# Slot tags and allocation order in a two-layer SSD, neighbourhood-attention and mLSTM encoder: the gate-row scratch of the mLSTM layer and the SSD norm vector's load

A Trainium2 kernel in Tile, reviewed for correctness before it was run.

## The reference

~~~python
import math
import jax, jax.numpy as jnp
from jax import lax
import numpy as np
D_MODEL = 1024
BATCH = 1
SEQ = 256
DEPTH = 2
GRID_W = 64
N_EVEN = (DEPTH + 1) // 2
N_ODD = DEPTH // 2
D_FF = 4 * D_MODEL
NORM_EPS = 1e-6
SSD_HEAD_DIM = 64
SSD_WIDTH = D_MODEL
SSD_HEADS = SSD_WIDTH // SSD_HEAD_DIM
SSD_GROUPS = 2
SSD_STATE = 128
SSD_CONV = 5
SSD_CHUNK = 128
SSD_CONV_CH = SSD_WIDTH + 2 * SSD_GROUPS * SSD_STATE
NA_HEAD_DIM = 64
NA_WIDTH = D_MODEL
NA_HEADS = NA_WIDTH // NA_HEAD_DIM
NA_KH_MAX = 8
NA_KW = 16
AB_IN = SSD_WIDTH + SSD_CONV_CH + 2 * SSD_HEADS + 3 * NA_WIDTH
AB_MIX = SSD_WIDTH + NA_WIDTH
ML_HEADS = 8
ML_DV = 2 * D_MODEL // ML_HEADS
ML_DK = ML_DV // 2
ML_CHUNK = 128
ML_WIDTH = ML_HEADS * ML_DV
ML_QK = ML_HEADS * ML_DK
ML_IN = 2 * ML_QK + 2 * ML_WIDTH + 4 * ML_HEADS
kernel_name = "hybrid_ssd_natten_mlstm_encoder"
def rmsnorm(x, g):
    xf = x.astype(jnp.float32)
    y = xf * lax.rsqrt(jnp.mean(xf * xf, axis=-1, keepdims=True) + NORM_EPS)
    return (y * g.astype(jnp.float32)).astype(x.dtype)
def modulate(h, shift, scale):
    return h * (1 + scale[:, None, :]) + shift[:, None, :]
def centred_dwconv(u, w, b):
    pad = w.shape[0] // 2
    out = lax.conv_general_dilated(u, w[:, None, :].astype(u.dtype), window_strides=(1,),
                                   padding=[(pad, pad)], dimension_numbers=('NWC', 'WIO', 'NWC'),
                                   feature_group_count=u.shape[-1])
    return out + b
def segsum(a):
    T = a.shape[-1]
    cs = jnp.cumsum(a, axis=-1)
    diff = cs[..., :, None] - cs[..., None, :]
    mask = jnp.tril(jnp.ones((T, T), dtype=bool))
    return jnp.where(mask, diff, -jnp.inf)
def ssd_scan(xh, dt, a, bm, cm):
    Bsz, L, H, P = xh.shape
    G, N = bm.shape[-2:]
    R = H // G
    T = SSD_CHUNK
    nc = L // T
    X = (xh * dt[..., None]).reshape(Bsz, nc, T, G, R, P)
    adt = (dt * a).reshape(Bsz, nc, T, G, R).transpose(0, 3, 4, 1, 2)
    Bc = bm.reshape(Bsz, nc, T, G, N)
    Cc = cm.reshape(Bsz, nc, T, G, N)
    a_cs = jnp.cumsum(adt, axis=-1)
    Lmat = jnp.exp(segsum(adt))
    cb = jnp.einsum('bctgn,bcsgn->bgcts', Cc, Bc)
    y_diag = jnp.einsum('bgrcts,bcsgrp->bctgrp', cb[:, :, None] * Lmat, X)
    decay_states = jnp.exp(a_cs[..., -1:] - a_cs)
    states = jnp.einsum('bctgn,bgrct,bctgrp->bcgrpn', Bc, decay_states, X)
    states = jnp.concatenate([jnp.zeros_like(states[:, :1]), states], axis=1)
    chunk_decay = jnp.exp(segsum(jnp.pad(a_cs[..., -1], ((0, 0), (0, 0), (0, 0), (1, 0)))))
    new_states = jnp.einsum('bgrzc,bcgrpn->bzgrpn', chunk_decay, states)
    states = new_states[:, :-1]
    y_off = jnp.einsum('bctgn,bcgrpn,bgrct->bctgrp', Cc, states, jnp.exp(a_cs))
    return (y_diag + y_off).reshape(Bsz, L, H, P)
def ssd_branch(z, xbc, dt_raw, conv_w, conv_b, dt_bias, a_log, d_skip, norm_g):
    f32 = jnp.float32
    xbc = jax.nn.silu(centred_dwconv(xbc, conv_w, conv_b)).astype(f32)
    xs, bm, cm = jnp.split(xbc, [SSD_WIDTH, SSD_WIDTH + SSD_GROUPS * SSD_STATE], axis=-1)
    Bsz, L, _ = xs.shape
    xh = xs.reshape(Bsz, L, SSD_HEADS, SSD_HEAD_DIM)
    bm = bm.reshape(Bsz, L, SSD_GROUPS, SSD_STATE)
    cm = cm.reshape(Bsz, L, SSD_GROUPS, SSD_STATE)
    dt = jax.nn.softplus(dt_raw.astype(f32).reshape(Bsz, L, 2, SSD_HEADS) + dt_bias.astype(f32))
    a = -jnp.exp(a_log.astype(f32))
    y_f = ssd_scan(xh, dt[:, :, 0], a[0], bm, cm)
    fl = lambda t: jnp.flip(t, axis=1)
    y_b = fl(ssd_scan(fl(xh), fl(dt[:, :, 1]), a[1], fl(bm), fl(cm)))
    y = y_f + y_b + d_skip.astype(f32)[:, None] * xh
    y = y.reshape(Bsz, L, SSD_WIDTH)
    return rmsnorm(y * jax.nn.silu(z.astype(f32)), norm_g)
def na_branch(qkv, rpb):
    Bsz, L, _ = qkv.shape
    rows = L // GRID_W
    kh = min(NA_KH_MAX, rows)
    q, k, v = jnp.split(qkv.astype(jnp.float32), 3, axis=-1)
    grid = lambda t: t.reshape(Bsz, rows, GRID_W, NA_HEADS, NA_HEAD_DIM)
    q = grid(q) * (NA_HEAD_DIM ** -0.5)
    k = grid(k)
    v = grid(v)
    r_idx = np.arange(rows)
    row_start = np.clip(r_idx - kh // 2, 0, rows - kh)
    c_idx = np.arange(GRID_W)
    col_start = np.clip(c_idx - NA_KW // 2, 0, GRID_W - NA_KW)
    col_keys = col_start[:, None] + np.arange(NA_KW)[None, :]
    row_off = row_start[:, None] + np.arange(kh)[None, :] - r_idx[:, None] + NA_KH_MAX - 1
    col_off = col_keys - c_idx[:, None] + NA_KW - 1
    rpb = rpb.astype(jnp.float32)
    def one_row(args):
        q_r, rs, ro = args
        k_band = lax.dynamic_slice_in_dim(k, rs, kh, axis=1)
        v_band = lax.dynamic_slice_in_dim(v, rs, kh, axis=1)
        k_win = jnp.take(k_band, col_keys, axis=2)
        v_win = jnp.take(v_band, col_keys, axis=2)
        bias = rpb[:, ro[:, None, None], col_off[None, :, :]]
        s = jnp.einsum('bwhd,biwjhd->bhwij', q_r, k_win) + bias.transpose(0, 2, 1, 3)[None]
        p = jax.nn.softmax(s.reshape(Bsz, NA_HEADS, GRID_W, kh * NA_KW), axis=-1).reshape(s.shape)
        return jnp.einsum('bhwij,biwjhd->bwhd', p, v_win)
    out = lax.map(one_row, (q.transpose(1, 0, 2, 3, 4),
                            jnp.asarray(row_start, jnp.int32), jnp.asarray(row_off, jnp.int32)))
    return out.transpose(1, 0, 2, 3, 4).reshape(Bsz, L, NA_WIDTH)
def mlstm_chunkwise(q, k, v, i_pre, f_pre):
    Bsz, H, L, DK = q.shape
    DV = v.shape[-1]
    T = ML_CHUNK
    nc = L // T
    q = q.reshape(Bsz, H, nc, T, DK)
    k = k.reshape(Bsz, H, nc, T, DK)
    v = v.reshape(Bsz, H, nc, T, DV)
    ig = i_pre.reshape(Bsz, H, nc, T)
    b = jnp.cumsum(jax.nn.log_sigmoid(f_pre).reshape(Bsz, H, nc, T), axis=-1)
    g = b[..., -1]
    a = g[..., None] - b + ig
    m_loc = jnp.max(a, axis=-1)
    w = jnp.exp(a - m_loc[..., None])
    S_loc = jnp.einsum('bhct,bhctk,bhctv->bhckv', w, k, v)
    n_loc = jnp.einsum('bhct,bhctk->bhck', w, k)
    def step(carry, inp):
        C, n, m = carry
        S_c, n_c, m_c, g_c = inp
        m_new = jnp.maximum(g_c + m, m_c)
        s_old = jnp.exp(g_c + m - m_new)
        s_new = jnp.exp(m_c - m_new)
        C_new = s_old[..., None, None] * C + s_new[..., None, None] * S_c
        n_new = s_old[..., None] * n + s_new[..., None] * n_c
        return (C_new, n_new, m_new), (C, n, m)
    init = (jnp.zeros((Bsz, H, DK, DV), jnp.float32), jnp.zeros((Bsz, H, DK), jnp.float32),
            jnp.zeros((Bsz, H), jnp.float32))
    mv = lambda t: jnp.moveaxis(t, 2, 0)
    _, (C_prev, n_prev, m_prev) = lax.scan(step, init, (mv(S_loc), mv(n_loc), mv(m_loc), mv(g)))
    C_prev = jnp.moveaxis(C_prev, 0, 2)
    n_prev = jnp.moveaxis(n_prev, 0, 2)
    m_prev = jnp.moveaxis(m_prev, 0, 2)
    mask = jnp.tril(jnp.ones((T, T), dtype=bool))
    Dm = jnp.where(mask, b[..., :, None] - b[..., None, :] + ig[..., None, :], -jnp.inf)
    m_inter = b + m_prev[..., None]
    m_t = jnp.maximum(m_inter, jnp.max(Dm, axis=-1))
    sc = jnp.einsum('bhctk,bhcsk->bhcts', q, k) * jnp.exp(Dm - m_t[..., None])
    inter_scale = jnp.exp(m_inter - m_t)
    num = jnp.einsum('bhcts,bhcsv->bhctv', sc, v) + inter_scale[..., None] * jnp.einsum('bhctk,bhckv->bhctv', q, C_prev)
    den = jnp.sum(sc, axis=-1) + inter_scale * jnp.einsum('bhctk,bhck->bhct', q, n_prev)
    h = num / jnp.maximum(jnp.abs(den), jnp.exp(-m_t))[..., None]
    return h.reshape(Bsz, H, L, DV)
def mlstm_branch(proj, gate_b, head_g):
    Bsz, L, _ = proj.shape
    q, k, v, o, gates = jnp.split(proj.astype(jnp.float32),
                                  [ML_QK, 2 * ML_QK, 2 * ML_QK + ML_WIDTH, 2 * ML_QK + 2 * ML_WIDTH], axis=-1)
    heads = lambda t, d: t.reshape(Bsz, L, ML_HEADS, d).transpose(0, 2, 1, 3)
    q = heads(q, ML_DK) * (ML_DK ** -0.5)
    k = heads(k, ML_DK)
    v = heads(v, ML_DV)
    gates = (gates.reshape(Bsz, L, 4, ML_HEADS) + gate_b.astype(jnp.float32)).transpose(0, 2, 3, 1)
    h_f = mlstm_chunkwise(q, k, v, gates[:, 0], gates[:, 1])
    fl = lambda t: jnp.flip(t, axis=2)
    h_b = fl(mlstm_chunkwise(fl(q), fl(k), fl(v), fl(gates[:, 2]), fl(gates[:, 3])))
    h = (h_f + h_b).transpose(0, 2, 1, 3)
    h = rmsnorm(h, head_g.reshape(ML_HEADS, ML_DV))
    return jax.nn.sigmoid(o) * h.reshape(Bsz, L, ML_WIDTH)
def ssd_na_mixer(h, w_in, conv_w, conv_b, dt_bias, a_log, d_skip, ssd_norm, rpb, w_out):
    proj = h @ w_in
    s1 = SSD_WIDTH
    s2 = s1 + SSD_CONV_CH
    s3 = s2 + 2 * SSD_HEADS
    z, xbc, dt_raw, qkv = jnp.split(proj, [s1, s2, s3], axis=-1)
    y_ssd = ssd_branch(z, xbc, dt_raw, conv_w, conv_b, dt_bias, a_log, d_skip, ssd_norm)
    y_na = na_branch(qkv, rpb)
    y = jnp.concatenate([y_ssd.astype(jnp.float32), y_na], axis=-1)
    return y.astype(h.dtype) @ w_out
def mlstm_mixer(h, w_in, gate_b, head_g, w_out):
    y = mlstm_branch(h @ w_in, gate_b, head_g)
    return y.astype(h.dtype) @ w_out
def setup_inputs(seed: int = 0) -> dict:
    key = jax.random.key(seed)
    ks = jax.random.split(key, 20)
    nrm = lambda k, shape, s: jax.random.normal(k, shape, jnp.float32) * s
    x = nrm(ks[0], (BATCH, SEQ, D_MODEL), 1.0)
    c = nrm(ks[1], (BATCH, D_MODEL), 1.0)
    ada_w = nrm(ks[2], (DEPTH, D_MODEL, 6 * D_MODEL), 0.5 * D_MODEL ** -0.5)
    ada_b = nrm(ks[3], (DEPTH, 6 * D_MODEL), 0.02)
    norm_g = 1.0 + nrm(ks[4], (DEPTH, 4, D_MODEL), 0.02)
    mlp_w1 = nrm(ks[5], (DEPTH, D_MODEL, D_FF), D_MODEL ** -0.5)
    mlp_w2 = nrm(ks[6], (DEPTH, D_FF, D_MODEL), D_FF ** -0.5)
    ab_w_in = nrm(ks[7], (N_EVEN, D_MODEL, AB_IN), D_MODEL ** -0.5)
    ab_conv_w = nrm(ks[8], (N_EVEN, SSD_CONV, SSD_CONV_CH), SSD_CONV ** -0.5)
    ab_conv_b = nrm(ks[9], (N_EVEN, SSD_CONV_CH), 0.02)
    dt0 = jnp.exp(jax.random.uniform(ks[10], (N_EVEN, 2, SSD_HEADS), jnp.float32,
                                     minval=math.log(1e-3), maxval=math.log(1e-1)))
    ab_dt_bias = dt0 + jnp.log(-jnp.expm1(-dt0))
    ab_a_log = jnp.log(jax.random.uniform(ks[11], (N_EVEN, 2, SSD_HEADS), jnp.float32, minval=1.0, maxval=16.0))
    ab_d_skip = 1.0 + nrm(ks[12], (N_EVEN, SSD_HEADS), 0.02)
    ab_ssd_norm = 1.0 + nrm(ks[13], (N_EVEN, SSD_WIDTH), 0.02)
    ab_rpb = nrm(ks[14], (N_EVEN, NA_HEADS, 2 * NA_KH_MAX - 1, 2 * NA_KW - 1), 0.1)
    ab_w_out = nrm(ks[15], (N_EVEN, AB_MIX, D_MODEL), AB_MIX ** -0.5)
    ml_w_in = nrm(ks[16], (N_ODD, D_MODEL, ML_IN), D_MODEL ** -0.5)
    gate_base = jnp.array([0.0, 4.0, 0.0, 4.0], jnp.float32)[None, :, None]
    ml_gate_b = gate_base + nrm(ks[17], (N_ODD, 4, ML_HEADS), 0.1)
    ml_head_norm = 1.0 + nrm(ks[18], (N_ODD, ML_WIDTH), 0.02)
    ml_w_out = nrm(ks[19], (N_ODD, ML_WIDTH, D_MODEL), ML_WIDTH ** -0.5)
    return {"x": x, "c": c, "ada_w": ada_w, "ada_b": ada_b, "norm_g": norm_g,
            "mlp_w1": mlp_w1, "mlp_w2": mlp_w2,
            "ab_w_in": ab_w_in, "ab_conv_w": ab_conv_w, "ab_conv_b": ab_conv_b,
            "ab_dt_bias": ab_dt_bias, "ab_a_log": ab_a_log, "ab_d_skip": ab_d_skip,
            "ab_ssd_norm": ab_ssd_norm, "ab_rpb": ab_rpb, "ab_w_out": ab_w_out,
            "ml_w_in": ml_w_in, "ml_gate_b": ml_gate_b, "ml_head_norm": ml_head_norm, "ml_w_out": ml_w_out}
def reference(x, c, ada_w, ada_b, norm_g, mlp_w1, mlp_w2,
              ab_w_in, ab_conv_w, ab_conv_b, ab_dt_bias, ab_a_log, ab_d_skip, ab_ssd_norm, ab_rpb, ab_w_out,
              ml_w_in, ml_gate_b, ml_head_norm, ml_w_out):
    cond = jax.nn.silu(c)
    for layer in range(DEPTH):
        mod = cond @ ada_w[layer] + ada_b[layer]
        sh1, sc1, g1, sh2, sc2, g2 = jnp.split(mod, 6, axis=-1)
        h = modulate(rmsnorm(x, norm_g[layer, 0]), sh1, sc1)
        if layer % 2 == 0:
            j = layer // 2
            mixed = ssd_na_mixer(h, ab_w_in[j], ab_conv_w[j], ab_conv_b[j], ab_dt_bias[j], ab_a_log[j],
                                 ab_d_skip[j], ab_ssd_norm[j], ab_rpb[j], ab_w_out[j])
        else:
            j = layer // 2
            mixed = mlstm_mixer(h, ml_w_in[j], ml_gate_b[j], ml_head_norm[j], ml_w_out[j])
        x = x + g1[:, None, :] * rmsnorm(mixed, norm_g[layer, 1])
        h = modulate(rmsnorm(x, norm_g[layer, 2]), sh2, sc2)
        u = jnp.square(jax.nn.relu(h @ mlp_w1[layer])) @ mlp_w2[layer]
        x = x + g2[:, None, :] * rmsnorm(u, norm_g[layer, 3])
    return x
_first_inputs = setup_inputs
def setup_inputs(seed=0):
    import zlib
    import numpy as np
    out = dict(_first_inputs(seed))
    spreads = {}
    factors = {'ab_conv_b': 5.268,
     'ab_d_skip': 8.0,
     'ab_ssd_norm': 7.986,
     'ab_rpb': 8.0,
     'ml_head_norm': 8.0}
    for name, (base, spread) in spreads.items():
        noise = np.random.default_rng([zlib.crc32(name.encode()), seed]).standard_normal(out[name].shape)
        drawn = base * np.exp(spread * noise) if base else spread * noise
        out[name] = __import__('jax').numpy.asarray(drawn.astype(out[name].dtype))
    for name, factor in factors.items():
        out[name] = (out[name] * factor).astype(out[name].dtype)
    return out
_narrow_inputs = setup_inputs
def setup_inputs(seed=0):
    out = dict(_narrow_inputs(seed))
    wider = {'ab_d_skip': 11.51, 'ab_ssd_norm': 8.58, 'ab_rpb': 7.96, 'ml_head_norm': 11.4}
    for name, times in wider.items():
        mean = out[name].mean()
        out[name] = (mean + times * (out[name] - mean)).astype(out[name].dtype)
    return out
_drawn_inputs = setup_inputs
def setup_inputs(seed=0):
    import zlib
    import numpy as np
    out = dict(_drawn_inputs(seed))
    spreads = {}
    factors = {}
    for name, (base, spread) in spreads.items():
        noise = np.random.default_rng([zlib.crc32(name.encode()), seed]).standard_normal(out[name].shape)
        drawn = base * np.exp(spread * noise) if base else spread * noise
        out[name] = __import__('jax').numpy.asarray(drawn.astype(out[name].dtype))
    for name, factor in factors.items():
        out[name] = (out[name] * factor).astype(out[name].dtype)
    return out
~~~

## The kernel before

This version deadlocked:

~~~text
DeadlockException: Deadlock detected!
Tile bc_6475 (needed by I-6476, InstDMACopy from kernel.py::244) is waiting for a slot of tag 'bc' (without tag= or offset=, a tile's tag is its name) of pool 'tmp' (bufs=1); all of that tag's slots are held by bc_5110.
Tile bT_5092 (needed by I-5097, InstTensorCopy from kernel.py::892) is waiting for a slot of tag 'bT' (without tag= or offset=, a tile's tag is its name) of pool 'big' (bufs=1); all of that tag's slots are held by bT_4940.
Tile sd_5626 (needed by I-5627, InstMatmult from kernel.py::921) is waiting for a slot of tag 'sd' (without tag= or offset=, a tile's tag is its name) of pool 'sd' (bufs=2); all of that tag's slots are held by sd_5091, sd_5600.
Tile qk_6170 (needed by I-6174, InstTensorCopy from kernel.py::1011) is waiting for a slot of tag 'qk' (without tag= or offset=, a tile's tag is its name) of pool 'tmp' (bufs=2); all of that tag's slots are held by qk_4939, qk_5779.
Tile bt_6510 (needed by I-6515, InstTensorScalarPtr from kernel.py::1016) is waiting for a slot of tag 'bt' (without tag= or offset=, a tile's tag is its name) of pool 'big' (bufs=1); all of that tag's slots are held by bt_5780.
Tile cb_6511 (needed by I-6517, InstTensorScalarPtr from kernel.py::1016) is waiting for a slot of tag 'cb' (without tag= or offset=, a tile's tag is its name) of pool 'big' (bufs=1); all of that tag's slots are held by cb_5781.
[cut]
~~~

Parts that the change does not touch are left out, as marked.

~~~python
from collections import deque
from contextlib import ExitStack
import numpy as np
import concourse.bass as bass
import concourse.tile as tile
from concourse import mybir
from concourse._compat import with_exitstack
F32 = mybir.dt.float32
F32R = mybir.dt.float32r
BF16 = mybir.dt.bfloat16
AF = mybir.ActivationFunctionType
ALU = mybir.AluOpType
AX = mybir.AxisListType
PSUM = bass.MemoryType.PSUM
P = 128
D = 1024
KT = D // P
NT = 2
SEQ = 256
EPS = 1e-6
NEG = -1.0e30
RAW_BUFS = 3
SPLIT_AHEAD = 2
SPLIT_BUFS = 3
PREP_LEAD = 50
START_PE = 2
ML_RATE = 2
class Trunk:
    def __init__(self, ctx, tc, io):
# ... lines 30 to 32 left out
        pool = lambda name, bufs, **kw: ctx.enter_context(tc.tile_pool(name=name, bufs=bufs, **kw))
# ... lines 34 to 50 left out
    def bank(self):
        self.flip ^= 1
        if self.flip or self.only_sd:
            return self.sd.tile([P, 512], F32, name="sd")
        return self.yp.tile([P, 512], F32, name="yp")
    def abank(self):
        return self.acc.tile([P, 512], F32, name="acc")
# ... lines 58 to 95 left out
    def ada(self, ap, fn):
        self.slab(ap, ada=fn)
    def call(self, fn):
        self.event(lambda parts: fn())
    def run(self):
# ... lines 101 to 104 left out
        def load():
            while queue and len(raws) < RAW_BUFS:
                n = queue.popleft()
                ap, nh, hw, _, ada = self.slabs[n]
                raw = self.rawp.tile([P, 2048], F32, name="raw")
# ... lines 110 to 112 left out
        def prep(n, h):
# ... lines 114 to 121 left out
            if bufs:
                if h == 0:
                    wide[n] = [self.big.tile([P, 2048], F32R, name=b) for b in bufs]
                wh, wl = (v[:, h * hw:(h + 1) * hw] for v in wide[n])
            else:
                wh = self.whp.tile([P, 1024], F32R, name="wh")[:, :hw]
                wl = self.wlp.tile([P, 1024], F32R, name="wl")[:, :hw]
# ... lines 129 to 160 left out
    def setup(self):
        nc, io, const = self.nc, self.io, self.const
        def vec(name, shape, src):
            t = const.tile(shape, F32, name=name)
# ... lines 165 to 168 left out
        self.x = const.tile([P, NT, D], F32, name="x")
# ... lines 170 to 182 left out
        th = const.tile([P, KT], F32, name="cth")
        nc.scalar.activation(out=th, in_=self.cT, func=AF.Tanh, scale=0.5)
        nc.vector.scalar_tensor_tensor(out=th, in0=th, scalar=1.0, in1=self.cT, op0=ALU.add, op1=ALU.mult)
        self.cond = const.tile([P, KT], F32, name="cond")
        nc.vector.tensor_scalar(out=self.cond, in0=th, scalar1=0.5, scalar2=None, op0=ALU.mult)
        ones = const.tile([P, P], F32, name="ones")
        nc.vector.memset(ones, 1.0)
        self.nhalf = const.tile([P, 2], F32, name="nhalf")
        nc.vector.memset(self.nhalf, -0.5)
        def mask(name, cm, pat, cmp):
            m = const.tile([P, P], F32, name=name)
# ... lines 194 to 202 left out
        self.onesr = const.tile([P, P], F32R, name="onesr")
        nc.vector.tensor_copy(out=self.onesr, in_=ones)
        pick = const.tile([48, 16], F32, name="pick")
# ... lines 206 to 209 left out
        self.pick = const.tile([48, 16], F32R, name="pickr")
        nc.vector.tensor_copy(out=self.pick, in_=pick)
        self.identr = const.tile([P, P], F32R, name="identr")
        nc.vector.tensor_copy(out=self.identr, in_=self.ident)
        self.onezero = const.tile([P, 2], F32, name="onezero")
# ... lines 215 to 231 left out
    def add_ada(self, layer, j, where):
        st = {}
        def slab(s):
            def fn(raw):
                nc = self.nc
                if s == 0:
                    acc = st["acc"] = self.tmp.tile([P, D], F32, name="ada", bufs=1)
                    nc.gpsimd.memset(acc, 0.0)
                    nc.scalar.dma_start(out=acc[0:1, :], in_=self.io["ada_b"][layer, j])
                    if j % 3:
                        st["g"] = self.tmp.tile([P, D], F32, name="bc", bufs=1)
# ... lines 243 to 254 left out
    def ada_end(self, layer, j, acc, g):
        nc = self.nc
        out = self.tmp.tile([P, D], F32, name=("shift", "scale", "gate")[j % 3], bufs=1)
        for q in range(2):
            sl = slice(q * 512, (q + 1) * 512)
            hi = self.tmp.tile([P, 512], F32R, name="uh", bufs=3)
            lo = self.tmp.tile([P, 512], F32R, name="ul", bufs=3)
# ... lines 262 to 283 left out
    def squares(self, views):
        nc = self.nc
        ss = self.tmp.tile([P, 2], F32, name="ss", bufs=4)
        for i, v in enumerate(views):
            junk = self.tmp.tile([P, 512], BF16, name="junk", bufs=1)
            nc.scalar.activation(out=junk, in_=v, func=AF.Square, scale=1.0 / 32.0, accum_out=ss[:, i:i + 1])
        return ss
    def rstd_of(self, ss):
        nc = self.nc
        r = self.tmp.tile([P, 1], F32, name="rstd", bufs=4)
# ... lines 294 to 296 left out
    def sub_end(self, t, banks, out=None):
# ... lines 298 to 301 left out
        m = [self.tmp.tile([P, 512], F32, name="xn", bufs=4) for _ in hs]
# ... lines 303 to 315 left out
        if t == 0:
            self.hh = self.big.tile([P, KT, SEQ], F32R, name="hh")
            self.hl = self.big.tile([P, KT, SEQ], F32R, name="hl")
# ... lines 319 to 336 left out
    def log1p(self, e, shape):
        nc = self.nc
        z = self.tmp.tile(shape, F32, name="l1p_z", bufs=1)
        w = self.tmp.tile(shape, F32, name="l1p_w", bufs=1)
# ... lines 341 to 344 left out
        p = self.tmp.tile(shape, F32, name="l1p_p", bufs=1)
# ... lines 346 to 351 left out
    def start(self):
        nc, io = self.nc, self.io
        def begin():
            self.only_sd = True
            self.hh = self.big.tile([P, KT, SEQ], F32R, name="hh")
            self.hl = self.big.tile([P, KT, SEQ], F32R, name="hl")
            self.xn = self.big.tile([P, NT, D], F32, name="xt")
# ... lines 359 to 362 left out
            self.xc = [self.big.tile([P, 6, 260], F32, name=n) for n in ("y", "nay")]
            for v in self.xc:
                nc.gpsimd.memset(v, 0.0)
            zf = self.tmp.tile([P, 512], F32, name="s2", bufs=3)
            nc.vector.memset(zf, 0.0)
            zero = self.tmp.tile([P, 512], F32R, name="uh", bufs=3)
            nc.vector.tensor_copy(out=zero, in_=zf)
            self.cbk = [self.abank() for _ in range(4)] + [self.yp.tile([P, 512], F32, name="yp") for _ in range(2)]
            for b in self.cbk:
                nc.tensor.matmul(out=b, lhsT=zero[:, :P], rhs=zero, start=True, stop=False)
        def block(kt):
            def fn(raw):
                acc = self.tmp.tile([P, 256], F32, name="cva")
# ... lines 376 to 390 left out
                col = self.tmp.tile([P, 2], F32, name="adcol")
# ... lines 392 to 394 left out
                hf = self.tmp.tile([P, SEQ], F32, name="s2", bufs=3)
# ... lines 396 to 419 left out
        for kt in range(KT):
            self.ada(io["ada_first"][kt], block(kt))
            if kt == 2:
                self.call(self.setup_late)
            self.w(io["w_xbc"][kt], prod(kt), 0, 2, 768)
        def mid():
            self.only_sd = False
            self.xt = self.big.tile([P, NT, D], F32, name="xt")
            self.bT = self.big.tile([P, 2, SEQ], F32, name="bT")
            self.cTT = self.big.tile([P, 2, SEQ], F32, name="cTT")
            self.bt = self.big.tile([P, NT, 2, P], F32, name="bt")
        self.call(mid)
    def small_unit(self, name, side):
        nc = self.nc
        def fn(h, wh, wl):
            ps = self.abank()
            self.mm_ws(ps[:, :256], wh, wl, self.hh, self.hl)
            v = self.tmp.tile([32, SEQ], F32, name="s2", bufs=3)
# ... lines 438 to 446 left out
    def conv_side(self, ct, xc):
        nc = self.nc
        if ct < 8:
            a = self.tmp.tile([P, SEQ], F32, name="cva")
        elif ct < 10:
            a = self.bT[:, ct - 8, :]
        else:
            a = self.cTT[:, ct - 10, :]
        nc.scalar.activation(out=a, in_=xc[:, 0:SEQ], func=AF.Identity, scale=self.convw[:, ct, 0:1],
                             bias=self.convb[:, ct:ct + 1])
# ... lines 457 to 459 left out
        th = self.tmp.tile([P, SEQ], F32, name="s2", bufs=3)
# ... lines 461 to 469 left out
    def dt_side(self, ps):
        nc = self.nc
        v = self.tmp.tile([P, NT, 32], F32, name="dtv", bufs=1)
        nc.vector.tensor_tensor(out=v, in0=ps, in1=self.dtb.unsqueeze(1).broadcast_to([P, NT, 32]), op=ALU.add)
        yield
        e = self.tmp.tile([P, NT, 32], F32, name="dte", bufs=1)
# ... lines 476 to 478 left out
        self.dt = self.big.tile([P, NT, 32], F32, name="dt")
        nc.vector.scalar_tensor_tensor(out=self.dt, in0=v, scalar=0.0, in1=l, op0=ALU.max, op1=ALU.add)
        adt = self.tmp.tile([P, NT, 32], F32, name="dtv", bufs=1)
# ... lines 482 to 490 left out
        cs = self.tmp.tile([P, 4, 16], F32, name="dtc", bufs=1)
        nc.vector.tensor_copy(out=cs, in_=ps[:, :64])
        self.ncs = self.big.tile([P, 4, 16], F32, name="cs")
        nc.vector.tensor_scalar(out=self.ncs, in0=ps[:, :64], scalar1=-1.0, scalar2=None, op0=ALU.mult)
        dec = self.big.tile([P, 6, 16], F32, name="dec")
# ... lines 496 to 505 left out
        zf = self.tmp.tile([48, 512], F32, name="s2", bufs=3)
        nc.vector.memset(zf, 0.0)
        self.csr = self.big.tile([48, 512], F32R, name="csr")
# ... lines 509 to 511 left out
    def ssd_side(self):
# ... lines 513 to 515 left out
        self.y = self.big.tile([P, NT, D], F32, name="y")
        ps = self.bank()
        for c in range(NT):
            for g in range(2):
                i = 2 * g + c
                nc.tensor.matmul(out=ps[:, i * P:(i + 1) * P], lhsT=self.bT[:, g, c * P:(c + 1) * P],
                                 rhs=self.cTT[:, g, c * P:(c + 1) * P], start=True, stop=True)
        cb = self.big.tile([P, 4, P], F32, name="cb")
        nc.scalar.copy(out=cb, in_=ps)
        yield
        for g in range(2):
            gs = slice(g * 512, (g + 1) * 512)
            hs = slice(g * 8, (g + 1) * 8)
            for d in range(2):
                src, dst = d, 1 - d
                xw = self.tmp.tile([P, 512], F32, name="s2", bufs=3)
# ... lines 532 to 535 left out
                st = self.tmp.tile([P, 512], F32, name="s2", bufs=3)
                nc.scalar.copy(out=st, in_=ps)
                ps = self.bank()
                nc.tensor.matmul(out=ps, lhsT=self.cTT[:, g, dst * P:(dst + 1) * P], rhs=st, start=True, stop=True)
                yv = self.y[:, dst, gs]
                nc.vector.tensor_tensor(out=v3(yv), in0=v3(ps), in1=b64(self.cum[d][:, hs]), op=ALU.mult)
                t = self.tmp.tile([P, 512], F32, name="s2", bufs=3)
# ... lines 543 to 546 left out
        for hp in range(8):
            g = hp // 4
            e = self.tmp.tile([P, 2, 2, 2, P], F32, name="w4")
# ... lines 550 to 564 left out
            m = self.tmp.tile([P, 2, 2, P], F32, name="rm")
# ... lines 566 to 585 left out
    def na_qk_unit(self, j, which):
        nc = self.nc
        def fn(h, wh, wl):
            if h == 0:
                self.qkps = self.abank()
                if which == 0:
                    self.qk = self.tmp.tile([P, 2, 2, SEQ], F32, name="qk")
# ... lines 593 to 601 left out
    def na_side(self, pair, qk):
        nc = self.nc
        pts = []
        for i in range(2):
# ... lines 606 to 612 left out
            bias = self.tmp.tile([P, 320], F32, name="rpb")
            nc.sync.dma_start(out=bias, in_=self.io["rpb"][head])
            s = self.tmp.tile([P, 320], F32, name="nas")
            mx = self.tmp.tile([P, 2], F32, name="namx")
# ... lines 617 to 623 left out
            nsum = self.tmp.tile([P, 2], F32, name="nasum")
# ... lines 625 to 635 left out
                    nc.tensor.transpose(out=ps[:, (kk * 2 + f) * P:(kk * 2 + f + 1) * P],
                                        in_=pad[:, f, kk * P:(kk + 1) * P], identity=self.ident)
            pt = self.tmp.tile([P, 512], F32, name="nap")
            nc.scalar.copy(out=pt, in_=ps)
            pts.append(pt)
            yield
        ps = self.bank()
        for i in range(2):
            head = 2 * pair + i
            for kk in range(NT):
                nc.tensor.matmul(out=ps[i * 64:(i + 1) * 64, :256], lhsT=self.v[:, kk, head * 64:(head + 1) * 64],
                                 rhs=pts[i][:, kk * 256:(kk + 1) * 256], start=(kk == 0), stop=(kk == 1))
        nc.scalar.copy(out=self.nay[:, pair, :].rearrange("p (r f w) -> p f r w", r=4, f=2),
                       in_=ps[:, :256].rearrange("p (f r w) -> p f r w", f=2, r=4))
        yield
    def rows_mm(self, ps, t, i, wh, wl):
        ts = slice(t * P, (t + 1) * P)
        for k in range(2):
            kt = 2 * i + k
            self.mm_as([ps], k * 512, wh, wl, self.hh[:, kt, ts], self.hl[:, kt, ts], kt == 0, kt == KT - 1)
    def rows_unit(self, half, evac):
        def fn(h, wh, wl):
            if half == 0 and h == 0:
                self.rps = [self.abank() for _ in range(NT)]
            for t in range(NT):
                self.rows_mm(self.rps[t], t, 2 * half + h, wh, wl)
            if half == 1 and h == 1:
                for t in range(NT):
                    evac(t, self.rps[t])
        return fn
    def rows_head(self, aps, bufs, evac, late):
        def fn(parts):
            pss = []
            for t in range(NT):
                ps = self.abank()
                for i, (wh, wl) in enumerate(parts):
                    self.rows_mm(ps, t, i, wh, wl)
                pss.append(ps)
                if not late:
                    evac(t, ps)
            if late:
                for t in range(NT):
                    evac(t, pss[t])
        self.group(aps, [bufs, None], fn)
    def out_mm(self, t, k, wh, wl, xh, xl, first, last):
        ts = slice(t * P, (t + 1) * P)
        self.mm_as(self.ops[t], 0, wh, wl, xh[:, ts], xl[:, ts], first, last)
    def kslab_unit(self, s, get):
        def fn(h, wh, wl):
            if s == 0 and h == 0:
                self.ops = [[self.abank() for _ in range(2)] for _ in range(NT)]
            xh, xl = get(2 * s + h)
            for t in range(NT):
                self.out_mm(t, 2 * s + h, wh, wl, xh, xl, s == 0 and h == 0, False)
        return fn
    def kslab_tail(self, aps, bufs, s, get, out=None):
        def fn(parts):
            for t in range(NT):
                for i, (wh, wl) in enumerate(parts):
                    self.out_mm(t, 2 * s + i, wh, wl, *get(2 * s + i), False, i == 3)
                self.sub_end(t, self.ops[t], out)
        self.group(aps, [None, bufs], fn)
    def pair_t(self, rows, scale=None):
        nc = self.nc
        ps = self.bank()
        for k in range(2):
            for t in range(NT):
                nc.tensor.transpose(out=ps[:, (k * 2 + t) * P:(k * 2 + t + 1) * P], in_=rows(k, t),
                                    identity=self.ident)
        hi = self.tmp.tile([P, 2, SEQ], F32R, name="uh", bufs=3)
        lo = self.tmp.tile([P, 2, SEQ], F32R, name="ul", bufs=3)
        if scale is None:
            self.split_t(ps.rearrange("p (k t) -> p k t", k=2), hi, lo)
        else:
            for k in range(2):
                self.split_t(ps[:, k * 256:(k + 1) * 256], hi[:, k, :], lo[:, k, :], scale=scale(k))
        return hi, lo
    def pair_f(self, src):
        hi = self.tmp.tile([P, 2, SEQ], F32R, name="uh", bufs=3)
        lo = self.tmp.tile([P, 2, SEQ], F32R, name="ul", bufs=3)
        self.split_t(src, hi, lo)
        return hi, lo
    def mixer_out(self, ws, make, tail_bufs, a=None):
        pairs = {}
        n = len(ws)
        def prep(s):
            if s < n and s not in pairs:
                pairs[s] = make(s)
        def get(k):
            s = k // 2
            prep(s)
            if k % 2 == 0:
                prep(s + 1)
            return tuple(v[:, k % 2, :] for v in pairs[s])
        for s in range(n - 2):
            self.w(ws[s], self.kslab_unit(s, get), 3)
            if a:
                a(2 if s < n - 3 else 12)
        def ready():
            prep(n - 2)
            prep(n - 1)
        self.call(ready)
        self.kslab_tail(ws[n - 2:], tail_bufs, n - 2, get)
    def layer0(self):
        nc, io = self.nc, self.io
        a = self.spread([(0, 2), (0, 3), (0, 4)])
        self.start()
        self.small_unit("w_dt", self.dt_side)
        def begin():
            self.v = self.big.tile([P, NT, D], F32, name="v")
            self.qa.append(self.ssd_side())
            self.far = []
            for d, m in ((0, self.m_gt), (1, self.m_lt)):
                f = self.big.tile([P, 2, P], F32R, name=f"far{d}")
                nc.vector.tensor_scalar(out=f, in0=m.unsqueeze(1).broadcast_to([P, 2, P]), scalar1=NEG, scalar2=None,
                                        op0=ALU.mult)
                self.far.append(f)
            self.npad = [self.big.tile([P, 2, SEQ], F32, name=f"np{i}") for i in range(2)]
            for v in self.npad:
                nc.gpsimd.memset(v, 0.0)
        self.call(begin)
        for g in range(2):
            for half in range(2):
                def evac(t, ps, g=g):
                    nc.scalar.copy(out=self.v[:, t, g * 512:(g + 1) * 512], in_=ps)
                self.w(io["w_v"][g, half], self.rows_unit(half, evac), 2)
            a()
        def conv_done():
            while self.qa and self.qa[0].__name__ != "ssd_side":
                self.step(self.qa)
            self.step(self.qa)
            self.nay = self.big.tile([P, KT, SEQ], F32, name="nay")
        self.call(conv_done)
        for j in range(4):
            self.w(io["w_q"][j], self.na_qk_unit(j, 0), 3)
            self.w(io["w_k"][j], self.na_qk_unit(j, 1), 3)
            a()
        zss = {}
        def zside():
            for t in range(NT):
                r = self.rstd_of(zss[t])
                nc.vector.scalar_tensor_tensor(out=self.y[:, t, :], in0=self.y[:, t, :], scalar=r, in1=self.snorm,
                                               op0=ALU.mult, op1=ALU.mult)
                yield
        def load_snorm():
            self.snorm = self.big.tile([P, D], F32, name="v")
            nc.scalar.dma_start(out=self.snorm, in_=io["ssd_norm"].partition_broadcast(P))
        self.call(load_snorm)
        self.call(self.drain_a)
        for g in range(2):
            for half in range(2):
                def evac(t, ps, g=g):
                    sl = slice(g * 512, (g + 1) * 512)
                    th = self.tmp.tile([P, 512], F32, name="s2", bufs=3)
                    nc.scalar.activation(out=th, in_=ps, func=AF.Tanh, scale=0.5)
                    nc.vector.scalar_tensor_tensor(out=th, in0=th, scalar=1.0, in1=ps, op0=ALU.add, op1=ALU.mult)
                    yv = self.y[:, t, sl]
                    nc.vector.scalar_tensor_tensor(out=yv, in0=yv, scalar=0.5, in1=th, op0=ALU.mult, op1=ALU.mult)
                    if g == 0:
                        zss[t] = self.tmp.tile([P, 2], F32, name="zss")
                    junk = self.tmp.tile([P, 512], BF16, name="junk", bufs=1)
                    nc.scalar.activation(out=junk, in_=yv, func=AF.Square, scale=1.0 / 32.0,
                                         accum_out=zss[t][:, g:g + 1])
                self.w(io["w_z"][g, half], self.rows_unit(half, evac), 3)
            a()
        self.call(self.drain)
        self.call(lambda: self.qa.append(zside()))
        def make(s):
            if s < 4:
                return self.pair_f(self.nay[:, 2 * s:2 * s + 2, :])
            return self.pair_t(lambda k, t: self.y[:, t, (2 * s - 8 + k) * P:(2 * s - 7 + k) * P])
        self.mixer_out([io["ab_w_out"][(s + 4) % 8] for s in range(8)], make, ("xt", "v"), a)
    def mlp(self, layer, ada_js, head_bufs, out=None):
        nc, io = self.nc, self.io
        us = {}
        def head_evac(t, ps):
            m = self.tmp.tile([P, 512], F32, name="rm")
            nc.scalar.activation(out=m, in_=ps, func=AF.Relu)
            nc.vector.tensor_tensor(out=m, in0=m, in1=m, op=ALU.mult)
            ps = self.bank()
            for k in range(4):
                nc.tensor.transpose(out=ps[:, k * P:(k + 1) * P], in_=m[:, k * P:(k + 1) * P], identity=self.ident)
            for j in range(2):
                if t == 0:
                    us[j] = tuple(self.tmp.tile([P, 2, SEQ], F32R, name=n, bufs=3) for n in ("uh", "ul"))
                src = ps[:, j * 256:(j + 1) * 256].rearrange("p (k t) -> p k t", k=2)
                ts = slice(t * P, (t + 1) * P)
                self.split_t(src, us[j][0][:, :, ts], us[j][1][:, :, ts])
        self.rows_head([io["mlp_w1h"][layer, i] for i in range(2)], head_bufs, head_evac, False)
        a = self.spread(ada_js)
        def w1(j):
            def fn(h, wh, wl):
                if h == 0:
                    self.ups = self.bank()
                self.mm_ws(self.ups[:, h * 256:(h + 1) * 256], wh, wl, self.hh, self.hl)
                if h == 1:
                    m = self.tmp.tile([P, 512], F32, name="rm")
                    nc.scalar.activation(out=m, in_=self.ups, func=AF.Relu)
                    uh = self.tmp.tile([P, 2, SEQ], F32R, name="uh", bufs=3)
                    ul = self.tmp.tile([P, 2, SEQ], F32R, name="ul", bufs=3)
                    mv = m.rearrange("p (k t) -> p k t", k=2)
                    nc.scalar.activation(out=uh, in_=mv, func=AF.Square)
                    nc.vector.tensor_tensor(out=m, in0=m, in1=m, op=ALU.mult)
                    nc.vector.tensor_tensor(out=ul, in0=mv, in1=uh.bitcast(F32), op=ALU.subtract)
                    us[j] = (uh, ul)
            return fn
        def get(k):
            return tuple(v[:, k % 2, :] for v in us[k // 2])
        w2 = lambda j: self.w(io["mlp_w2"][layer, j], self.kslab_unit(j, get))
        n_ada, done = 4 * len(ada_js), 0
        for j in range(2, 16):
            self.w(io["mlp_w1"][layer, j - 2], w1(j))
            w2(j - 2)
            while done < n_ada and done * 14 <= (j - 1) * n_ada:
                a()
                done += 1
        self.kslab_tail([io["mlp_w2"][layer, j] for j in (14, 15)], ("xt", "y"), 14, get, out)
    def gates_side(self, ps):
        nc = self.nc
        gt = self.big.tile([P, NT, 32], F32, name="gt")
        nc.vector.tensor_tensor(out=gt, in0=ps, in1=self.gtb.unsqueeze(1).broadcast_to([P, NT, 32]), op=ALU.add)
        yield
        gv = gt.rearrange("p t (d w h) -> p t d w h", d=2, w=2)
        f = gv[:, :, :, 1, :]
        shape = [P, NT, 2, 8]
        e = self.tmp.tile(shape, F32, name="dte", bufs=1)
        nc.scalar.activation(out=e, in_=f, func=AF.Abs)
        nc.scalar.activation(out=e, in_=e, func=AF.Exp, scale=-1.0)
        l = self.log1p(e, shape)
        lf = self.tmp.tile(shape, F32, name="dtv", bufs=1)
        nc.vector.tensor_scalar(out=lf, in0=f, scalar1=0.0, scalar2=None, op0=ALU.min)
        nc.vector.tensor_tensor(out=lf, in0=lf, in1=l, op=ALU.subtract)
        yield
        ps = self.bank()
        o = lambda d, t: ps[:, (d * 2 + t) * 8:(d * 2 + t + 1) * 8]
        mm = nc.tensor.matmul
        mm(out=o(0, 0), lhsT=self.m_le, rhs=lf[:, 0, 0, :], start=True, stop=True)
        mm(out=o(0, 1), lhsT=self.m_le, rhs=lf[:, 1, 0, :], start=True, stop=False)
        mm(out=o(0, 1), lhsT=self.ones, rhs=lf[:, 0, 0, :], start=False, stop=True)
        mm(out=o(1, 1), lhsT=self.m_ge, rhs=lf[:, 1, 1, :], start=True, stop=True)
        mm(out=o(1, 0), lhsT=self.m_ge, rhs=lf[:, 0, 1, :], start=True, stop=False)
        mm(out=o(1, 0), lhsT=self.ones, rhs=lf[:, 1, 1, :], start=False, stop=True)
        gb = self.tmp.tile([P, 2, NT, 8], F32, name="dtc", bufs=1)
        nc.vector.tensor_copy(out=gb, in_=ps[:, :32].rearrange("p (d t h) -> p d t h", d=2, t=2))
        ga = self.big.tile([P, 2, NT, 8], F32, name="dt")
        self.nga = self.big.tile([P, 2, NT, 8], F32, name="cs")
        for t in range(NT):
            nc.vector.tensor_tensor(out=ga[:, :, t, :], in0=gv[:, t, :, 0, :], in1=gb[:, :, t, :], op=ALU.subtract)
        nc.vector.tensor_scalar(out=self.nga, in0=ga, scalar1=-1.0, scalar2=None, op0=ALU.mult)
        yield
        ps = self.bank()
        ar = self.big.tile([8, 2, SEQ], F32, name="bT")
        for d in range(2):
            for t in range(NT):
                c0 = (d * 2 + t) * P
                nc.tensor.transpose(out=ps[0:8, c0:c0 + P], in_=ga[:, d, t, :], identity=self.ident)
        nc.vector.tensor_copy(out=ar, in_=ps[0:8, :].rearrange("p (d t) -> p d t", d=2))
        m = self.big.tile([8, 2, SEQ], F32, name="cTT")
        zf = self.tmp.tile([48, 512], F32, name="s2", bufs=3)
        nc.vector.memset(zf, 0.0)
        self.mrow = self.big.tile([48, 512], F32R, name="csr")
        nc.vector.tensor_copy(out=self.mrow, in_=zf)
        for d in range(2):
            src, dst = ar[:, d, :], m[:, d, :]
            if d == 1:
                src, dst = src[:, ::-1], dst[:, ::-1]
            nc.vector.tensor_tensor_scan(out=dst, data0=src, data1=src, initial=0.0, op0=ALU.max, op1=ALU.max)
        self.row_parts(self.mrow, 8, m.rearrange("p d t -> p (d t)"))
        yield
        self.thr = self.big.tile([P, 2, NT, 8], F32, name="dec")
        ps = self.bank()
        for d in range(2):
            for t in range(NT):
                i = 2 * d + t
                nc.tensor.transpose(out=ps[:, i * 8:(i + 1) * 8], in_=m[:, d, t * P:(t + 1) * P],
                                    identity=self.ident[0:8, 0:8])
        nc.vector.tensor_tensor(out=self.thr, in0=ps[:, :32].rearrange("p (d t h) -> p d t h", d=2, t=2), in1=gb,
                                op=ALU.add)
        nc.scalar.activation(out=self.thr, in_=self.thr, func=AF.Exp, scale=-1.0)
        yield
    SPAN = {(0, 0): (0, 0, 256), (0, 1): (256, 128, 128), (1, 0): (0, 0, 128), (1, 1): (128, 0, 256)}
    def ml_scores(self, h):
        nc = self.nc
        sps = self.bank()
        for s in range(NT):
            nc.tensor.matmul(out=sps[:, s * 256:(s + 1) * 256], lhsT=self.kT[:, h, s * P:(s + 1) * P],
                             rhs=self.qT[:, h, :], start=True, stop=True)
        mps = self.bank()
        for d in range(2):
            nc.tensor.matmul(out=mps[:, d * 256:(d + 1) * 256], lhsT=self.pick[:, h:h + 1].broadcast_to([48, P]),
                             rhs=self.mrow[:, d * 256:(d + 1) * 256], start=True, stop=True)
        e = self.tmp.tile([P, 2, 384], F32, name="w4")
        for (d, s), (c0, t0, n) in self.SPAN.items():
            nc.scalar.activation(out=e[:, d, c0:c0 + n], in_=mps[:, d * 256 + t0:d * 256 + t0 + n], func=AF.Relu,
                                 bias=self.nga[:, d, s, h:h + 1])
        nc.scalar.activation(out=e, in_=e, func=AF.Exp, scale=-1.0)
        for d in range(2):
            blk = e[:, d].rearrange("p (b t) -> p b t", t=P)[:, 0:3:2, :]
            cm = -1 if d == 0 else 1
            nc.gpsimd.affine_select(out=blk, in_=blk, pattern=[[0, 2], [-cm, P]], base=0, channel_multiplier=cm,
                                    compare_op=ALU.is_ge, fill=0.0)
        for (d, s), (c0, t0, n) in self.SPAN.items():
            nc.vector.tensor_tensor(out=e[:, d, c0:c0 + n], in0=sps[:, s * 256 + t0:s * 256 + t0 + n],
                                    in1=e[:, d, c0:c0 + n], op=ALU.mult)
        names = (("xn", 4),) * 4 if h % 2 == 0 else (("rm", 2), ("rm", 2), ("nap", 2), ("nap", 2))
        tiles = [self.tmp.tile([P, 384], F32R, name=n, bufs=b) for n, b in names]
        eh, el = tiles[:2], tiles[2:]
        for d in range(2):
            self.split_t(e[:, d], eh[d], el[d])
        return eh, el
    def ml_head(self, h, eh, el):
        nc = self.nc
        hv = h % 2
        vh, vl = self.vparts[h // 2]
        vl = vl[hv]
        hd = self.big.tile([P, NT, SEQ], F32, name=f"np{h % 2}")
        ss = self.tmp.tile([P, NT], F32, name="mlss")
        for t in range(NT):
            num = [self.bank() for _ in range(2)]
            for d in range(2):
                keys = [s for s in range(NT) if (s <= t if d == 0 else s >= t)]
                jobs = []
                for s in keys:
                    c0, t0, _ = self.SPAN[d, s]
                    cs = slice(c0 + t * P - t0, c0 + (t + 1) * P - t0)
                    jobs += [(eh[d][:, cs], vh[:, s, hv, :]), (eh[d][:, cs], vl[:, s, :]),
                             (el[d][:, cs], vh[:, s, hv, :])]
                for i, (lt, rt) in enumerate(jobs):
                    nc.tensor.matmul(out=num[d][:, 0:258], lhsT=lt, rhs=rt, start=(i == 0), stop=(i == len(jobs) - 1))
            den = self.tmp.tile([P, 2], F32, name="mlden")
            for d in range(2):
                c = den[:, d:d + 1]
                dv = num[d][:, 256:257]
                nc.vector.scalar_tensor_tensor(out=c, in0=dv, scalar=-1.0, in1=self.thr[:, d, t, h:h + 1],
                                               op0=ALU.mult, op1=ALU.max)
                nc.vector.tensor_tensor(out=c, in0=dv, in1=c, op=ALU.max)
            nc.vector.reciprocal(out=den, in_=den)
            nc.scalar.activation(out=hd[:, t, :], in_=num[0][:, 0:256], func=AF.Copy, scale=den[:, 0:1])
            nc.vector.scalar_tensor_tensor(out=hd[:, t, :], in0=num[1][:, 0:256], scalar=den[:, 1:2],
                                           in1=hd[:, t, :], op0=ALU.mult, op1=ALU.add)
            junk = self.tmp.tile([P, 512], BF16, name="junk", bufs=1)
            nc.scalar.activation(out=junk[:, :256], in_=hd[:, t, :], func=AF.Square, scale=1.0 / 16.0,
                                 accum_out=ss[:, t:t + 1])
            yield
        nc.vector.tensor_scalar(out=ss, in0=ss, scalar1=EPS, scalar2=None, op0=ALU.add)
        nc.gpsimd.tensor_tensor(out=ss, in0=ss, in1=self.nhalf, op=ALU.pow)
        for t in range(NT):
            nc.vector.tensor_scalar(out=self.so[t][:, h * 256:(h + 1) * 256], in0=hd[:, t, :],
                                    scalar1=ss[:, t:t + 1], scalar2=0.5, op0=ALU.mult, op1=ALU.mult)
        self.heads_done = h + 1
        yield
    def ml_side(self):
        s = {}
        for h in range(2):
            s[h] = self.ml_scores(h)
            yield
        for h in range(8):
            while h // 2 not in self.vparts:
                yield
            yield from self.ml_head(h, *s.pop(h))
            if h + 2 < 8:
                s[h + 2] = self.ml_scores(h + 2)
                yield
    def layer1(self, head_bufs):
        nc, io = self.nc, self.io
        self.vparts = {}
        self.heads_done = 0
        def v_evac(g):
            def evac(t, ps):
                if t == 0:
                    self.vh = self.tmp.tile([P, NT, 2, 258], F32R, name="qk")
                    tags = (("bT", "cTT"), ("bt", "cb"))[g % 2]
                    self.vl = [self.big.tile([P, NT, 258], F32R, name=n) for n in tags]
                vh, vl = self.vh, self.vl
                nc.scalar.copy(out=vh[:, t, :, 0:256], in_=ps.rearrange("p (h d) -> p h d", h=2))
                nc.vector.tensor_copy(out=vh[:, t, :, 256:258],
                                      in_=self.onezero.unsqueeze(1).broadcast_to([P, 2, 2]))
                for hv in range(2):
                    nc.vector.tensor_tensor(out=vl[hv][:, t, 0:256], in0=ps[:, hv * 256:(hv + 1) * 256],
                                            in1=vh[:, t, hv, 0:256].bitcast(F32), op=ALU.subtract)
                    nc.vector.tensor_scalar(out=vl[hv][:, t, 256:258], in0=self.onezero, scalar1=0.0,
                                            scalar2=None, op0=ALU.mult)
                if t == 1:
                    self.vparts[g] = (vh, vl)
            return evac
        def o_evac(g):
            def evac(t, ps):
                while self.heads_done < 2 * g + 2:
                    self.step(self.qb)
                th = self.tmp.tile([P, 512], F32, name="s2", bufs=3)
                nc.scalar.activation(out=th, in_=ps, func=AF.Tanh, scale=0.5)
                dst = self.so[t][:, g * 512:(g + 1) * 512]
                nc.vector.scalar_tensor_tensor(out=dst, in0=th, scalar=1.0, in1=dst, op0=ALU.add, op1=ALU.mult)
            return evac
        self.rows_head([io["ml_w_v"][0, i] for i in range(2)], head_bufs, v_evac(0), True)
        a = self.spread([(1, 2), (1, 3), (1, 4)])
        self.small_unit("w_gates", self.gates_side)
        def begin():
            self.qT = self.big.tile([P, KT, SEQ], F32, name="xt")
            self.kT = self.big.tile([P, KT, SEQ], F32, name="y")
        self.call(begin)
        for which in range(2):
            for j in range(4):
                def fn(h, wh, wl, which=which, j=j):
                    if h == 0:
# ... lines 1041 to 1048 left out
        def chain():
            self.drain()
            self.so = [self.big.tile([P, 2 * D], F32, name=n) for n in ("v", "nay")]
            self.qb.append(self.ml_side())
        self.call(chain)
        for kind, g in (("v", 1), ("o", 0), ("v", 2), ("o", 1), ("v", 3), ("o", 2), ("o", 3)):
            evac = v_evac(g) if kind == "v" else o_evac(g)
# ... lines 1056 to 1144 left out
def kernel(**inputs):
# ... lines 1146 to 1150 left out
    for name, a in arrays.items():
        feeds[f"in_{name}"] = a
        aps[name] = nc.dram_tensor(f"in_{name}", a.shape, mybir.dt.from_np(a.dtype), kind="ExternalInput").ap()
    aps["out"] = nc.dram_tensor("out_0", (SEQ, D), F32, kind="ExternalOutput").ap()
# ... lines 1155 to 1159 left out
~~~

## The change

The kernel runs a two-layer encoder on 256 tokens, streaming weight slabs while generator-style side chains are traced between the matmuls. Large SBUF tiles share single-slot tags in the pool `big`, so a tile can be written only after the previous holder of its tag is finished. The change moves the mLSTM gate rows `ar` and `m` from tags `bT` and `cTT` to `np0` and `np1`, because the low parts of the first value group now occupy the former. It also loads the SSD norm vector into tag `v` only after the side chains have drained, when the attention values there are no longer needed.

~~~diff
--- before.py
+++ after.py
@@ -779,9 +779,8 @@
                 yield
         def load_snorm():
             self.snorm = self.big.tile([P, D], F32, name="v")
             nc.scalar.dma_start(out=self.snorm, in_=io["ssd_norm"].partition_broadcast(P))
-        self.call(load_snorm)
         self.call(self.drain_a)
         for g in range(2):
             for half in range(2):
                 def evac(t, ps, g=g):
@@ -798,8 +797,9 @@
                                          accum_out=zss[t][:, g:g + 1])
                 self.w(io["w_z"][g, half], self.rows_unit(half, evac), 3)
             a()
         self.call(self.drain)
+        self.call(load_snorm)
         self.call(lambda: self.qa.append(zside()))
         def make(s):
             if s < 4:
                 return self.pair_f(self.nay[:, 2 * s:2 * s + 2, :])
@@ -883,15 +883,15 @@
             nc.vector.tensor_tensor(out=ga[:, :, t, :], in0=gv[:, t, :, 0, :], in1=gb[:, :, t, :], op=ALU.subtract)
         nc.vector.tensor_scalar(out=self.nga, in0=ga, scalar1=-1.0, scalar2=None, op0=ALU.mult)
         yield
         ps = self.bank()
-        ar = self.big.tile([8, 2, SEQ], F32, name="bT")
+        ar = self.big.tile([8, 2, SEQ], F32, name="np0")
         for d in range(2):
             for t in range(NT):
                 c0 = (d * 2 + t) * P
                 nc.tensor.transpose(out=ps[0:8, c0:c0 + P], in_=ga[:, d, t, :], identity=self.ident)
         nc.vector.tensor_copy(out=ar, in_=ps[0:8, :].rearrange("p (d t) -> p d t", d=2))
-        m = self.big.tile([8, 2, SEQ], F32, name="cTT")
+        m = self.big.tile([8, 2, SEQ], F32, name="np1")
         zf = self.tmp.tile([48, 512], F32, name="s2", bufs=3)
         nc.vector.memset(zf, 0.0)
         self.mrow = self.big.tile([48, 512], F32R, name="csr")
         nc.vector.tensor_copy(out=self.mrow, in_=zf)
~~~

## The check

The check is the build for the chip, then a run in the instruction-level simulator with its race detector on. The run must end, and the outputs must be finite and agree with the reference within bounds. The ways it can end:

A. it passes
B. a data race: two accesses to the same memory (SBUF, PSUM or DRAM) that nothing orders, a PSUM bank conflict among them
C. a semaphore race: a wait that different increments can meet, or an increment or clear that is not ordered with a wait and can change what the wait sees
D. deadlock or hang: instructions wait on each other for ever, whether the build finds the cycle, the simulator stops, or the run times out
E. NaN or inf turns up in an output or on the way
F. wrong values: finite, but they differ from the reference by more than the check allows
G. a read of memory that was never written or still holds another tile's data, or an access out of bounds
H. the build refuses the kernel: no space, an operand or instruction that the hardware rules do not allow, or a check of the builder such as low-precision accumulation
I. the chip stops the program with an error

## The review, before the run

**Old cycle (tags `bT`, `cTT`, one slot each).** `v_evac(0)` allocates `self.vl` under `("bT", "cTT")`. It is traced before `small_unit("w_gates", ...)`. Those tiles stay live until heads 0 and 1 have multiplied by them. Heads need `self.mrow`, which comes from `m`, which comes from `ar`, and `ar` wanted `bT`. This matches bT_5092 waiting on bT_4940. The other reported waits follow from it:
- sd_5091 is the PSUM bank feeding the `ar` copy.
- sd_5600 is head 0's `sps`, which waits for `mrow`.
- `qk`, `bt` and `cb` wait for heads that cannot run.

**New tags `np0`, `np1`.** The earlier holders are `self.npad[0]` and `self.npad[1]`, used only by the attention side. Layer 0 drains that with `self.call(self.drain)`. The next holders are `hd` in `ml_head`, under `name=f"np{h % 2}"`.
- `ar` is last read by `tensor_tensor_scan`.
- `m` is last read by `row_parts` and the `thr` transposes.
- `chain()` calls `self.drain()` before `self.qb.append(self.ml_side())`, so all these reads are traced before the first `hd`. No cycle.

Size: `[8, 2, SEQ]` F32 is 2 KiB per partition, the same as `npad` and `hd`, so the pool does not grow. Only partitions 0–7 are written and read.

**Value groups.** `qk` has two slots, and each `vl` tag has one. The order is v0, v1, o0, v2, o1, v3, o2, o3. `o_evac(g)` loops `while self.heads_done < 2 * g + 2`.
- Heads 0–1 are traced before v2 reuses `qk`, `bT` and `cTT`.
- Heads 2–3 are traced before v3 reuses `qk`, `bt` and `cb`.
- `vparts[g]` exists before each `o_evac(g)`, so the tracing loop ends.

**Score tiles.** Even heads take four `xn` slots. Odd heads take two `rm` and two `nap`. `ml_scores(h + 2)` is traced after all of `ml_head(h)`. Demand equals capacity and never exceeds it.

**PSUM.** `bank()` alternates `sd` and `yp`. `ml_head` holds two banks and consumes both before its yield. `ml_scores` holds two. `rps` holds two accumulator banks. The mixer's four `abank()` tiles are traced after o3's evacuation. In `gates_side` the accumulation groups within a bank are opened and closed one after another, so a later `start=True` does not break an earlier sum. This agrees with the Trainium skill's PSUM page, where a start clears bits and not data.

**`snorm` (tag `v`).** The order is now `drain`, `load_snorm`, append `zside`. All reads of `self.v` precede the new tile, and `zside` still reads an assigned, loaded `self.snorm`. The z evacuation does not use it. The mixer tail's wide tile on `v` comes six output slabs later. Even if its split is traced early, `zside` does not depend on it.

**Numerics.**
- `M_t - a_s` is non-negative where the mask keeps it, and the Relu clamps the rest, so `Exp` cannot overflow.
- The four `SPAN` pieces cover all 384 columns of `e` for each direction.
- Both `affine_select` directions have the right sign.
- Initial value 0 in the scan matches the reference's `m = 0`.
- The denominator is at least `thr`, which is positive.
- The 0.5 in `so` pairs with `1 + tanh`.

**Races.** The touched code has no hand-written semaphore. Tile orders slot reuse.

**Least trust.** The rest of layer 1 (the mixer tail tags and `head_bufs` in the omitted lines) was never scheduled past the old cycle. A second slot conflict or a numerical error there would show only now. The failure report shows layer 0 was fully scheduled, since layer 1's v0 and v1 had been written. The same tail and head machinery therefore worked once.

Chances: A 64, B 3, C 1, D 15, E 3, F 8, G 2, H 3, I 1.

Forecast: A.

## The result

The version passed the check.

## Why

The old report pins the first cycle. In code order `v_evac(0)` comes first: it creates `vh`, then `vl` on tags `bT` and `cTT`, and the consecutive numbers qk_4939 and bT_4940 fit that. `gates_side` comes later. Its bank is sd_5091, `ar` is bT_5092, four transposes follow, and I-5097 is the copy at line 892, `nc.vector.tensor_copy(out=ar, ...)`. So the waiter `ar` wanted the slot that the earlier `vl` held.

`vl` is released only after head 0 reads it. Head 0 needs `self.mrow`, which `row_parts` fills from `m`, which the scan fills from `ar`. That closes the circle. `m` on `cTT` would have closed a second one through head 1, which reads `vl[1]`.

The new tags break both circles. On `np0` and `np1` the code order is `self.npad`, then `ar` and `m`, then `hd` in `ml_head`.
- The attention side that reads `npad` is drained in layer 0 by `self.call(self.drain)`, and it needs nothing from layer 1.
- The reads of `ar` and `m` are traced before any `hd`, because `chain()` calls `self.drain()` before `self.qb.append(self.ml_side())`.
- Data runs the same way: `hd` needs `mrow` and `thr`, and both come from `m`.

All three kinds of tile take 2 KiB per partition, so the pool does not grow. Had only `ar` been moved, `m` would still have waited on `cTT` for head 1, which needs `m` (not run).

Behind the old cycle stood the other waits. qk_6170 is the third `qk` tile after groups 0 and 1, and bt_6510 waits on group 1's bt_5780. With heads able to run, `while self.heads_done < 2 * g + 2` traces heads 0 and 1 before group 2, and heads 2 and 3 before group 3. Each slot is therefore freed by work that precedes its next user. Score tiles stay within capacity because `ml_scores(h + 2)` follows `ml_head(h)`: four `xn` for even heads, two `rm` and two `nap` for odd ones. The pass confirms that nothing further down, including the mixer tail, held a second cycle.

`snorm` on tag `v` is now created after the drain, so reads of `self.v` precede its DMA in code order. It is also before `zside` is appended, so `zside` finds it loaded. Loading it after that append would be safe only while no step of `zside` had yet read `self.snorm` (not run).

The evidence does not show that the `snorm` move was needed. No printed wait names `v`, though the list is cut. Counting lines from the hunk header puts line 921 at the `sps` matmul. The gap from sd_5600 to sd_5626 fits one trip of `ml_scores` if `split_t`, which is left out, issues two instructions. On that count head 0's `sps` had been written, from `qT` and `kT`, and so from layer 0's finished output, with the load still early. Neither half of the change was run alone.

How the `bc` wait ties in lies in omitted lines of `add_ada` and `ada_end`. The numerics were not touched, and the comparison with the reference settles them within its bounds.

## On a chip

The Trainium skill's ScalarE page measures `exp` off by up to 165 ULP for inputs in [1,2), and this kernel uses `Exp` in `gates_side` and `ml_scores`. The margin to the check's bounds is not shown, and neither is any timing on a chip.

## The review in hindsight

The forecast was right. Two steps decided it. One traced `vl`, head, `mrow`, `m`, `ar` as one circle. The other ordered `npad`, `ar`/`m` and `hd` on the new tags through the drain in `chain()`. The review also followed the waits behind the first one (`qk`, `bt`, `cb`) instead of stopping at the tag that had been renamed.

One inference was weaker than it reads: "The failure report shows layer 0 was fully scheduled, since layer 1's v0 and v1 had been written." A tile takes its slot at its first write. The first write to a `vl` tile can be the `tensor_scalar` of line 1016, which fills columns 256 and 257 from `onezero` and needs no layer 0 result. The report itself shows bt_6510 needed first by that very line. The firmer sign is sd_5091, written by transposes of the gate values, and sd_5600, which the review itself named as head 0's `sps`. Both need data that passed through layer 0.

The same sign shows that layer 0 got through with the load in its old place. The review did not say whether that half of the change was needed.

## What to carry to other kernels

When a slot deadlock is mended by renaming a tag, list every holder of the new tag in code order and, if the tag has one slot, check that no reader or writer of a holder needs a later holder's data. Check every scratch tile in the chain, not just the one the report names: here two scratch tiles each shared a tag with values whose readers needed them.

When a deadlock report is used as proof of progress, pick a held tile whose first write needs the data in question. A fill from a constant can take the slot early.
